# A change to a kernel

A Trainium2 kernel in raw Bass. Each change is traced through the code before it is run; then its result is given, and at the end why.

## The inputs

From the reference program:

~~~python
D_MODEL = 2048
BATCH = 1
SEQ = 256
DEPTH = 1
CONV_CH = 1024
CONV_K = 31
N_HEADS = 8
QK_NOPE = 128
QK_ROPE = 64
V_HEAD = 128
QK_HEAD = QK_NOPE + QK_ROPE
Q_LORA = 768
KV_LORA = 512
ATTN_CH = N_HEADS * V_HEAD
MIX_WIDTH = CONV_CH + ATTN_CH
IN_COLS = 2 * CONV_CH + Q_LORA + KV_LORA + QK_ROPE
ROPE_THETA = 10000.0
Q_BLOCK = 128
D_FF = ((8 * D_MODEL // 3 + 255) // 256) * 256
EPS = 1e-6
MIX_WIDTH_2 = D_MODEL
HEAD_DIM = 128
ATTN_WIDTH = MIX_WIDTH_2 // 2
ATTN_HEADS = ATTN_WIDTH // HEAD_DIM
KV_HEADS = 2
GQA_GROUP = ATTN_HEADS // KV_HEADS
WINDOW = 128
ATTN_BLOCK = 128
GLA_WIDTH = MIX_WIDTH_2 - ATTN_WIDTH
GLA_HEADS = 4
GLA_KEY_WIDTH = GLA_WIDTH // 2
GLA_DK = GLA_KEY_WIDTH // GLA_HEADS
GLA_DV = GLA_WIDTH // GLA_HEADS
GLA_DECAY_RANK = 16
GLA_GATE_NORMALIZER = 16.0
GLA_CHUNK = 64
D_FF_2 = 5632
CONV_WIDTH = 3
NORM_EPS = 1e-6
IN_TOTAL = sum(IN_WIDTHS)
_drawn_inputs = setup_inputs
def setup_inputs(seed=0):
    out = dict(first_inputs(seed))
    for name, value in second_inputs(seed + 1).items():
        if name != "x":
            out[name + "_2"] = value
    return out
def setup_inputs(seed=0):
    import zlib
    import numpy as np
    out = dict(_drawn_inputs(seed))
    spreads = {}
    factors = {'conv_ln_b': 3.958,
     'norm1_g_2': 5.277,
     'attn_q_norm_g_2': 8.0,
     'attn_k_norm_g_2': 8.0,
     'attn_sink_2': 8.0,
     'gla_ba_fwd_2': 7.547,
     'gla_ba_bwd_2': 7.451,
     'gla_out_norm_g_2': 8.0,
     'norm2_g_2': 5.915,
     'conv_b_2': 6.333}
    for name, (base, spread) in spreads.items():
        noise = np.random.default_rng([zlib.crc32(name.encode()), seed]).standard_normal(out[name].shape)
        drawn = base * np.exp(spread * noise) if base else spread * noise
        out[name] = __import__('jax').numpy.asarray(drawn.astype(out[name].dtype))
    for name, factor in factors.items():
        out[name] = (out[name] * factor).astype(out[name].dtype)
    return out
~~~

## The kernel

This version passes the check below. Parts that the changes do not touch are left out, as marked.

~~~python
from contextlib import ExitStack
import numpy as np
import concourse.bass as bass
from concourse import mybir
F32 = mybir.dt.float32
F32R = mybir.dt.float32r
I32 = mybir.dt.int32
ALU = mybir.AluOpType
ACT = mybir.ActivationFunctionType
X = mybir.AxisListType.X
P = 128
SEQ = 256
# ... lines 13 to 15 left out
NB = 512
EPS = 1e-6
RING = 4
# ... lines 19 to 33 left out
DFF = 5632
FC = DFF // P
FB = DFF // NB
# ... lines 37 to 39 left out
GH, DK, DV, RANK, CHUNK = 4, 128, 256, 16, 64
# ... lines 41 to 54 left out
SHAPES = []
def _phase(blocks, tiles, width):
    start = len(SHAPES)
    SHAPES.extend([(kc, width(b)) for b in range(blocks) for kc in tiles])
# ... lines 59 to 71 left out
T_FF1 = _phase(2 * FB, [2] * 8, lambda b: NB)
# ... lines 73 to 78 left out
T_FF2 = _phase(2 * FB, [2] * 8, lambda b: NB)
# ... lines 80 to 84 left out
SUM_AT = {(0, 6): 0, (0, 8): 1, (0, 11): 2, (0, 14): 3, (0, 16): 4,
          (1, 6): 5, (1, 8): 6, (1, 10): 7, (1, 13): 8, (1, 15): 9, (1, 18): 10, (2, 12): 11}
SUM_PAIRS = [7, 10, 13, 15, 17] + [7, 9, 12, 14, 16, 3, 18]
SUMS1 = len(SEVEN[0])
def seven_count(q, p):
    return sum(len(SEVEN[i]) for i in range(q)) + sum(i < p for i in SEVEN[q])
def sum_index(q, p):
    return SUM_PAIRS.index(p) if q == 0 else SUM_PAIRS.index(p, SUMS1)
def dn_tile(q, p, b):
# ... lines 94 to 99 stand in the diff
F_XT1, F_LAT, F_MIX1, F_XT2, F_FF1 = 0, 8, 13, 21, 29
F_XT3 = F_FF1
F_MIX2, F_XT4 = F_XT3 + 8, F_XT3 + 16
def tp_bank(F):
    return 4 + (F + (2 if F >= F_XT3 else 0)) % 4
GAINS = [("pre_mix_norm", KD), ("q_norm", QC), ("kv_norm", KVC), ("conv_b", CC), ("conv_ln_g", CC),
         ("conv_ln_b", CC), ("conv_out_norm", CC), ("attn_out_norm", CC), ("pre_ffn_norm", KD),
         ("norm1_g_2", KD), ("norm2_g_2", KD)]
# ... lines 108 to 113 left out
def build(nc, a, out):
    ctx = ExitStack()
    with ctx:
# ... lines 117 to 123 left out
        def sem(name):
            return ctx.enter_context(nc.semaphore(name))
# ... lines 126 to 130 left out
        raw = sb("raw", [P, RING, 2, NB])
        w_hi = sb("w_hi", [P, RING, 2, NB], F32R)
        w_lo = sb("w_lo", [P, RING, 2, NB], F32R)
# ... lines 134 to 202 left out
        prod_s = stage[:, 1].rearrange("p c s -> p (c s)").rearrange("p (t n) -> p t n", t=TOK)
        raw_s = gate_s
        prod_T = stage[:, 2]
        cg, cval = stage[:, 1], stage[:, 2]
        a_s = attn1[:, :, 0:NB]
        sg_s = attn1[:, :, NB:2 * NB]
        kpe = attn1[:, :, 0:3 * ROPE]
        pos = kpeT[:, 0, 0:TOK].bitcast(I32)
# ... lines 211 to 216 stand in the diff
            sem("params_landed"), sem("late_landed"), sem("grow_landed"), sem("out_landed"))
        rows_landed = sem("rows_landed")
        ident_ready, consts_ready, masks_ready = sem("ident_ready"), sem("consts_ready"), sem("masks_ready")
        rows_T, gains_ready = sem("rows_T"), sem("gains_ready")
        dve_step, act_step, pool_step = sem("dve_step"), sem("act_step"), sem("pool_step")
        ms_ready, rstd_ready, sq_done = sem("ms_ready"), sem("rstd_ready"), sem("sq_done")
        u_ready, cu_ready, cu_free = sem("u_ready"), sem("cu_ready"), sem("cu_free")
        conv_first, conv_tap = sem("conv_first"), sem("conv_tap")
        trig_arg, trig_abs, trig_done = sem("trig_arg"), sem("trig_abs"), sem("trig_done")
        at_T, at_qk, at_S, at_max, at_exp, at_PT, at_pT, at_PV, at_out = (
            sem("at_T"), sem("at_qk"), sem("at_S"), sem("at_max"), sem("at_exp"), sem("at_PT"), sem("at_pT"),
            sem("at_PV"), sem("at_out"))
        rope_ready, kpe_ready = sem("rope_ready"), sem("kpe_ready")
        qpe_half, qpe_T, qpe_copied = sem("qpe_half"), sem("qpe_T"), sem("qpe_copied")
        ln_mm, ln_dve, ln_act = sem("ln_mm"), sem("ln_dve"), sem("ln_act")
        mix_conv, conv_hi, y_ready = sem("mix_conv"), sem("conv_hi"), sem("y_ready")
        conv_silu, ln_centre, ln_square = sem("conv_silu"), sem("ln_centre"), sem("ln_square")
        first_hi, first_chunk = sem("first_hi"), sem("first_chunk")
        first_half, row_sq0 = sem("first_half"), sem("row_sq0")
        row_sq, row_y, x_new = sem("row_sq"), sem("row_y"), sem("x_new")
        ct_center, ct_free, cg_silu, prod_ready, aT_hi_ready, aT_ready, conv2_step = (
            sem("ct_center"), sem("ct_free"), sem("cg_silu"), sem("prod_ready"),
            sem("aT_hi_ready"), sem("aT_ready"), sem("conv2_step"))
        gate_turned, value_turned = sem("gate_turned"), sem("value_turned")
        comb_ready, comb_hi, comb_split, comb_used = sem("comb_ready"), sem("comb_hi"), sem("comb_split"), sem("comb_used")
        sums_ready, sums_hi, sums_split = sem("sums_ready"), sem("sums_hi"), sem("sums_split")
        ff_sums_ready, ff_sums_hi, ff_sums_split = sem("ff_sums_ready"), sem("ff_sums_hi"), sem("ff_sums_split")
        ff_ready, ff_hi, ff_split, ff_used = sem("ff_ready"), sem("ff_hi"), sem("ff_split"), sem("ff_used")
        ff_copied, ff_step, ff_added, ff_value = sem("ff_copied"), sem("ff_step"), sem("ff_added"), sem("ff_value")
        first_copied, extra_free, extra_in = sem("first_copied"), sem("extra_free"), sem("extra_in")
        turned, turn_rounded, turn_split = sem("turned"), sem("turn_rounded"), sem("turn_split")
        gl_mm, gl_act, gl_dve = sem("gl_mm"), sem("gl_act"), sem("gl_dve")
        fac_diff, fac_exp, fac_ready = sem("fac_diff"), sem("fac_exp"), sem("fac_ready")
        g_AT, g_at, g_KT, g_kt, g_SS, g_st, g_O, g_o = (
            sem("g_AT"), sem("g_at"), sem("g_KT"), sem("g_kt"), sem("g_SS"), sem("g_st"), sem("g_O"), sem("g_o"))
        mix2_ready, gate2_ready = sem("mix2_ready"), sem("gate2_ready")
        qk_normed, at_sum, half_added = sem("qk_normed"), sem("at_sum"), sem("half_added")
# ... lines 254 to 260 left out
        def a_sum(k, i):
            hi, lo = sum_slot(k)
            return hi[:, i, :], lo[:, i, :]
# ... lines 264 to 271 left out
        w_in2, w_out2, w_up2, w_down2 = (chunks(a["w_in_2"]), chunks(a["w_out_2"]), chunks(a["w_up_2"]),
# ... lines 273 to 276 left out
        def cols(n, w=NB):
            return bass.ts(n, w)
        def in_sbuf(eng, B, base=0):
            eng.wait_ge(gemm_free[B % 2], base + B // 2 + 1)
# ... lines 281 to 294 left out
        def _(sp):
            x_in = a["x"][0].rearrange("(t p) n -> p t n", p=P)
            def gain_loads(lo, hi):
                n = sum(k for _, k in GAINS[1:lo])
                for name, k in GAINS[lo:hi]:
                    sp.dma_start(rows[n:n + k, 0, :], a[name].rearrange("o (c p) -> (o c) p", p=P)).then_inc(params_landed, 16)
                    n += k
            def conv_loads():
                taps = a["conv_w"][0].rearrange("k (c p) -> (k c) p", p=P)
                sp.dma_start(rows[:, 1, :], taps[0:P, :]).then_inc(params_landed, 16)
                sp.dma_start(rows[0:TAPS * CC - P, 2, :], taps[P:TAPS * CC, :]).then_inc(params_landed, 16)
# ... lines 306 to 308 left out
                sp.dma_start(rows[0:2 * FC, 6, :], a["conv_b_2"].rearrange("o (c p) -> (o c) p", p=P)).then_inc(params_landed, 16)
            def other_loads():
                sp.dma_start(invf[:], a["inv_freq"].to_broadcast([P, 96])).then_inc(params_landed, 16)
                sp.dma_start(pos, a["positions"].rearrange("o (t p) -> p (o t)", p=P),
                             allow_slow_non_contiguous=True).then_inc(params_landed, 16)
                sp.dma_start(sinkb[:], a["attn_sink_2"].to_broadcast([P, HEADS])).then_inc(params_landed, 16)
            def load(c0, step, w, k0, at):
                kc, width = SHAPES[c0]
                s = c0 % RING
                if c0 >= RING:
                    sp.wait_ge(lo_ready, c0 - RING + 1 + step)
                sp.dma_start(raw[:, s, :kc, :width], w[:, k0:k0 + kc, at]).then_inc(raw_landed[s], 16)
            def load_block(c0, step, w, tiles, at):
                k0 = 0
                for n, kc in enumerate(tiles):
                    load(c0 + n, step, w, k0, at)
                    k0 += kc
            def load_gate(b, n):
                c0 = T_IN1 + 8 * b + n
                s = c0 % RING
                if c0 >= RING:
                    sp.wait_ge(lo_ready, c0 - RING + 1)
                for i in range(2):
                    at = i * CONV + b * GW
                    sp.dma_start(raw[:, s, :, cols(i, GW)], w_in[:, 2 * n:2 * n + 2, at:at + GW]).then_inc(raw_landed[s], 16)
            for n in range(2):
                sp.dma_start(x_sb[:, :, cols(n, GW)], x_in[:, :, cols(n, GW)]).then_inc(x_landed[n], 16)
                load_gate(0, n)
            for n in range(1, 4):
                sp.dma_start(x_sb[:, :, cols(n)], x_in[:, :, cols(n)]).then_inc(x_landed[n + 1], 16)
# ... lines 339 to 351 left out
            for b in range(3):
                load_block(T_IN1 + 8 * (GATES + b), 0, w_in, [2] * 8, slice(2 * CONV + b * LATW, 2 * CONV + (b + 1) * LATW))
            for b in range(3):
                load_block(T_UQ + 3 * b, 0, w_uq, [2] * 3, cols(b))
            for b in range(4):
                load_block(T_UKV + 2 * b, 0, w_ukv, [2] * 2, cols(b))
            for g, (n, i) in enumerate(OUT1_TILES):
                load(T_OUT1 + g, 0, w_out, CC * (1 - g // 16) + 2 * i, cols(n))
                if g == 9:
                    sp.wait_ge(at_T, HEADS)
                    sp.dma_start(grow_out[:], a["post_mix_norm"].to_broadcast([P, DM])).then_inc(grow_landed, 16)
            def ff1(j):
                load_block(T_FF1, 16 * j, w_gate, [2] * 8, cols(j))
                load_block(T_FF1 + 8, 16 * j, w_up, [2] * 8, cols(j))
            ff1(0)
            with sp.Fori(1, FF1_LAST + 1) as j:
                load_block(T_FF1, 16 * j, w_gate, [2] * 8, cols(j))
                for n in range(8):
                    load(T_FF1 + 8 + n, 16 * j, w_up, 2 * ((n + 7) % 8), cols(j))
            with sp.Fori(FF1_LAST + 1, FB) as j:
                ff1(j)
            def group_loads(q, w, n0):
                for p, b in dn_order():
                    load(dn_tile(q, p, b), 0, w, 2 * p, cols(n0 + b))
            group_loads(0, w_down, 0)
            for n in range(2):
                load_block(T_DN1B + 24 * n, 0, w_down, DN_TILES, cols(2 + n))
            for b, n in enumerate(B2_ORDER):
                load_block(T_IN2 + 8 * b, 0, w_in2, [2] * 8, slice(n * W2, (n + 1) * W2))
                if b == 0:
                    sp.wait_ge(row_y, 8)
                    for i, name in enumerate(("attn_q_norm_g_2", "attn_k_norm_g_2")):
                        sp.dma_start(gqk[:, i, :], a[name].to_broadcast([P, HD])).then_inc(late_landed, 16)
                    sp.dma_start(gla_g[:], a["gla_out_norm_g_2"].to_broadcast([P, DV])).then_inc(late_landed, 16)
                    for d, name in enumerate(("fwd", "bwd")):
                        sp.dma_start(wa2[0:RANK, d, :], a[f"gla_wa2_{name}_2"][0]).then_inc(late_landed, 16)
                        sp.dma_start(wa2[RANK:RANK + 1, d, :], a[f"gla_ba_{name}_2"]).then_inc(late_landed, 16)
            for g in range(16):
                load(T_OUT2 + g, 0, w_out2, CC + 2 * (g % 4), cols(g // 4))
            for g, (b, i) in enumerate(OUT2_TILES):
                load(T_OUT2 + 16 + g, 0, w_out2, 2 * PAIR_ORDER[i], cols(b))
            for n in range(8):
# ... lines 394 to 401 stand in the diff
                sp.wait_ge(row_y, 9 + n)
                sp.dma_start(out[0, :, cols(n)].rearrange("(t p) n -> p t n", p=P), x_sb[:, :, cols(n)])\
                  .then_inc(out_landed, 16)
            sp.wait_ge(row_y, 11)
            sp.dma_start(out[0, 0:P, 2 * NB:], x_sb[:, 0, 2 * NB:]).then_inc(out_landed, 16)
            for n in range(2, 4):
                sp.wait_ge(row_y, 10 + n)
                sp.dma_start(out[0, P:2 * P, cols(n)], x_sb[:, 1, cols(n)]).then_inc(out_landed, 16)
            sp.wait_ge(out_landed, 16 * 5)
        R = {}
# ... lines 412 to 419 left out
        def r_of(tensor, name, lo=0, n=None):
            at, k = R[name]
            return tensor[:, at + lo:at + lo + (k - lo if n is None else n)]
        @block.gpsimd
        def _(pool):
# ... lines 425 to 437 left out
            for d, (m, c) in enumerate([(-1, 1), (1, -1)]):
# ... lines 439 to 449 left out
            def rotate(part):
# ... lines 451 to 463 left out
                pool.tensor_tensor(x1, r3, r2, ALU.subtract)
                pool.tensor_tensor(x2, r4, r1, ALU.add).then_inc(rope_ready, 1)
                pool.wait_ge(rope_ready, part + 2)
            pool.wait_ge(consts_ready, 2)
            for n, name in enumerate(R_ORDER):
                pool.wait_ge(ms_ready, n + 1)
                k = R[name][1]
                pool.tensor_tensor(r_of(rstd, name), r_of(ms, name), minus_half[:, 0:k],
                                   ALU.pow).then_inc(rstd_ready, 1)
                if name in ("k", "qa"):
                    rotate([q[0] for q in QK_PARTS].index(name))
# ... lines 475 to 480 stand in the diff
                kc, width = SHAPES[c0]
                s = c0 % RING
                pe.wait_ge(lo_ready, c0 + 1 + step)
                for k in range(kc):
                    if k == 1 and second:
                        second()
                    for t in range(TOK):
                        o = banks(t, width)
                        first, last = start and k == 0, stop and k == kc - 1
                        xh, xl = A[0][:, k0 + k, t * P:(t + 1) * P], A[1][:, k0 + k, t * P:(t + 1) * P]
                        wh, wl = w_hi[:, s, k, :width], w_lo[:, s, k, :width]
                        pe.matmul(o, xh, wh, start=first, stop=False)
                        pe.matmul(o, xh, wl, start=False, stop=False)
                        mm = pe.matmul(o, xl, wh, start=False, stop=last)
                mm.then_inc(tile_used, 1)
            def gemm_by_half(c0, step, A, k0, kcs, banks, start):
                for t in range(TOK):
                    k = k0
                    for n, kc in enumerate(kcs):
                        s = (c0 + n) % RING
                        if t == 0:
                            pe.wait_ge(lo_ready, c0 + n + 1 + step)
                        for i in range(kc):
                            o = banks(t, NB)
                            first, last = start and n == 0 and i == 0, n == len(kcs) - 1 and i == kc - 1
                            xh, xl = A[0][:, k, t * P:(t + 1) * P], A[1][:, k, t * P:(t + 1) * P]
                            wh, wl = w_hi[:, s, i, :], w_lo[:, s, i, :]
# ... lines 508 to 515 left out
            def pair(p):
                return lambda t, width: ps[:, 2 * p + t, :width]
            H = (hT_hi, hT_lo)
# ... lines 519 to 526 left out
            def with_fills(c0, F, src, ready, banks):
# ... lines 528 to 530 left out
                for n in range(8):
                    if n == 0:
                        pe.wait_ge(first_chunk, 1 if F == F_XT2 else 2)
                        gemm_tile(c0, 0, H, 0, banks, True, False, lambda: pe.wait_ge(tp_free, F + 1))
# ... lines 535 to 583 left out
            def in1_tiles(lo, hi):
                for g in range(lo, hi):
                    b, n = divmod(g, 8)
                    if n == 0 and b >= 2:
                        pe.wait_ge(gemm_free[b % 2], b // 2)
# ... lines 589 to 601 left out
            def up_tiles(lo, hi):
                for g in range(lo, hi):
                    b, n = divmod(g, 3)
                    B = 7 + b
                    if n == 0:
                        pe.wait_ge(gemm_free[B % 2], B // 2)
# ... lines 608 to 668 left out
            def ukv_tile(g):
                b, n = divmod(g, 2)
                B = 10 + b
                if n == 0:
                    pe.wait_ge(gemm_free[B % 2], B // 2)
                pe.wait_ge(tp_free, F_LAT + 4 + n)
                gemm_tile(T_UKV + g, 0, L, QC + 2 * n, pair(B % 2), n == 0, n == 1)
            def out1_tile(g):
                n, i = OUT1_TILES[g]
                half = g // 16
                if i == 0 and half == 0:
                    pe.wait_ge(gemm_free[n % 2], 7 + n // 2)
                if i == 0 and half == 1 and n < 2:
                    pe.wait_ge(gemm_free[n], 9)
# ... lines 683 to 754 left out
            def ff_tiles(c0, step, p, lo, hi):
                for n in range(lo, hi):
                    gemm_tile(c0 + n, step, H, 2 * n, pair(p), n == 0, n == 7)
# ... lines 758 to 764 left out
            def ff_seven(j):
# ... lines 766 to 771 left out
                pe.wait_ge(lo_ready, c + 1 + step)
                three(ps[:, 4, :], a11, b11, True, True)
                three(ps[:, 0, :], a12, b21, False, True).then_inc(tile_used, 1)
                pe.wait_ge(gemm_free[1], G_FF1 + j)
                pe.wait_ge(lo_ready, c + 2 + step)
# ... lines 777 to 783 left out
            def ff_value_tile(n, j):
                c = T_FF1 + 8 + n
                pe.wait_ge(lo_ready, c + 1 + 16 * j)
# ... lines 787 to 793 left out
            with pe.Fori(1, FF1_LAST + 1) as j:
                pe.wait_ge(gemm_free[0], G_FF1 + j)
# ... lines 796 to 800 left out
            with pe.Fori(FF1_LAST + 1, FB) as j:
                pe.wait_ge(gemm_free[0], G_FF1 + j)
                ff_tiles(T_FF1, 16 * j, 0, 0, 8)
                pe.wait_ge(gemm_free[1], G_FF1 + j)
                ff_tiles(T_FF1 + 8, 16 * j, 1, 0, 8)
            A = (aT_hi, aT_lo)
            pe.wait_ge(gemm_free[0], G_FF1 + FB)
# ... lines 808 to 815 left out
            def dn_seven(q, p):
# ... lines 817 to 819 left out
                pe.wait_ge(lo_ready, ca + 1)
                three(dn_extra(q, 0), a_half(p, 0, 0), in_ring(ca, 0), first, last)
                three(dn_bank(q, 0, 0), a_half(p, 1, 0), in_ring(ca, 1), False, False).then_inc(tile_used, 1)
                pe.wait_ge(lo_ready, cb + 1)
# ... lines 824 to 836 left out
            for p, b in dn_order():
                if (p, b) == (0, 1):
                    pe.wait_ge(gemm_free[1], G_FF1 + FB)
                if (p, b) == (DN_PAIRS - 2, 0):
                    pe.wait_ge(turn_split, FB)
# ... lines 842 to 850 left out
            def in2_tiles(lo, hi):
                for g in range(lo, hi):
                    b, n = divmod(g, 8)
                    if n == 0:
                        pe.wait_ge(gemm_free[b % 2], G_IN2 + b // 2)
# ... lines 856 to 1034 left out
            pe.wait_ge(gemm_free[0], G_FF2)
            for g in range(32):
# ... lines 1037 to 1049 left out
                if g < 16:
# ... lines 1051 to 1054 left out
                    if i == 0 and b == 1:
                        pe.wait_ge(gemm_free[1], G_FF2)
# ... lines 1057 to 1066 left out
                        else:
                            pe.wait_ge(x_new, 16 + b + 1)
                if 27 <= g < 31:
                    x4_fill(g - 27)
                gemm_tile(T_OUT2 + g, 0, H, k0, pair(b % 2), i == 0, i == 3)
            for n in range(8):
                pe.wait_ge(tp_free, F_XT4 + n + 1)
                gemm_tile(T_FF2 + n, 0, H, 2 * XT4_ORDER[n], pair(0), n == 0, n == 7)
                if n < 4:
# ... lines 1076 to 1085 stand in the diff
                    for b in range(2):
                        for p in range(DN_PAIRS - 2, DN_PAIRS):
                            c = dn_tile(2, p, b)
                            if t == 0:
                                pe.wait_ge(lo_ready, c + 1)
                            three(dn_bank(2, t, b), a_half(p, 0, t), in_ring(c, 0), False, False)
                            mm = three(dn_bank(2, t, b), a_half(p, 1, t), in_ring(c, 1), False, p == DN_PAIRS - 1)
                            if t == 1:
                                mm.then_inc(tile_used, 1)
                        if t == 0:
                            mm.then_inc(first_half, 1)
            for q in (1, 2):
                for p, b in dn_order():
                    if q == 1 and (p, b) == (0, 1):
                        pe.wait_ge(gemm_free[1], G_FF2 + FB)
                    if q == 1 and (p, b) == (DN_PAIRS - 2, 0):
                        pe.wait_ge(aT_ready, FB)
# ... lines 1103 to 1110 left out
        def _(act):
            done = [0]
            def split_hi(c0, step):
                kc, width = SHAPES[c0]
                s = c0 % RING
                act.wait_ge(raw_landed[s], landed(c0, step))
                if c0 >= RING:
                    act.wait_ge(tile_used, c0 - RING + 1 + step)
                act.activation(w_hi[:, s, :kc, :width], raw[:, s, :kc, :width], ACT.Copy).then_inc(hi_ready, 1)
            def hi_upto(n):
                for g in range(done[0], n):
                    split_hi(g, 0)
                done[0] = max(done[0], n)
            def hi_tiles(c0, step, lo, hi):
                for g in range(c0 + lo, c0 + hi):
                    split_hi(g, step)
# ... lines 1127 to 1131 left out
            def fill_hi(F, dst, k, gain=None, apart=False):
                act.wait_ge(tp_ready, F + 1)
                b = tp_bank(F)
                for i in range(2):
# ... lines 1136 to 1138 left out
                    ins = act.activation(dst[:, k + i, :], ps[:, b, i * SEQ:(i + 1) * SEQ], ACT.Copy,
                                         **({"scale": gains[:, at:at + 1]} if gain else {}))
# ... lines 1141 to 1147 left out
            act.activation(gains[:, 0:KD], ps[:, 0, 0:KD], ACT.Copy).then_inc(gains_ready, 1)
            act.wait_ge(gains_ready, 1)
            for n in range(8):
                fill_hi(F_XT1 + n, hT_hi, 2 * n, ("pre_mix_norm", 2 * n))
                if n == 7:
                    act.wait_ge(rows_T, 2)
                    act.activation(gains[:, KD:G_ROWS], ps[:, 2, NB - G_ROWS + KD:NB], ACT.Copy)
                    act.activation(convw[:], ps[:, 2, 0:TAPS * CC], ACT.Copy).then_inc(gains_ready, 1)
                    act.wait_ge(rows_T, 3)
                    act.activation(conv2[:].rearrange("p k c -> p (k c)"), ps[:, 3, 0:8 * FC], ACT.Copy).then_inc(gains_ready, 1)
# ... lines 1158 to 1167 left out
            def scaled(B, gend, dst, name, at, width, func=ACT.Copy, free=True):
# ... lines 1169 to 1171 left out
                ins.then_inc(gemm_free[B % 2], 1)
            def gate_evac(b):
# ... lines 1174 to 1179 left out
                for t in range(TOK):
                    ins = act.activation(sg_s[:, t, at:at + GW], ps[:, 2 * (b % 2) + t, GW:2 * GW], ACT.Sigmoid,
                                         scale=r_of(rstd, "x0", t, 1))
                ins.then_inc(gemm_free[b % 2], 1)
            def cu_evac(b):
                act.wait_ge(cu_ready, b + 1)
                act.activation(uT[:, 2 * b:2 * b + 2, TAPS - 1:], ps[:, 6 + b % 2, :].rearrange("p (c s) -> p c s", c=2),
                               ACT.Copy).then_inc(cu_free, 1)
# ... lines 1188 to 1205 left out
            def z1_block(b):
                act.wait_ge(tile_used, T_IN1 + 8 * (b + 5))
                for t in range(TOK):
                    ins = act.activation(z1[:, t, b * 448:(b + 1) * 448], ps[:, 2 * (b % 2) + t, :448], ACT.Copy,
                                         scale=r_of(rstd, "x0", t, 1))
                ins.then_inc(gemm_free[b % 2], 1)
# ... lines 1212 to 1233 left out
            def attn1_qk(h):
# ... lines 1235 to 1237 left out
                act.activation(qkT[:, h % 2].rearrange("p i s -> p (i s)"), ps[:, 4, :], ACT.Copy).then_inc(at_qk, 1)
# ... lines 1239 to 1246 left out
            def attn1_pT(h):
# ... lines 1248 to 1250 left out
                act.activation(att1_p[:, h % 2, :], ps[:, 6, 0:3 * P], ACT.Copy).then_inc(at_pT, 1)
            def attn1_out(h):
                act.wait_ge(at_PV, h + 1)
                act.wait_ge(at_sum, h + 1)
                for t in range(TOK):
                    ins = act.activation(attn1[:, t, h * VD:(h + 1) * VD], ps[:, 7, t * P:(t + 1) * P], ACT.Copy,
                                         scale=asum[:, h % 2, 1, t:t + 1])
# ... lines 1258 to 1263 left out
            def qpe_copy(half, bank):
                act.wait_ge(qpe_T, half + 1)
                act.activation(qpeT[:, 2 * half:2 * half + 2, :].rearrange("p k s -> p (k s)"), ps[:, bank, :],
                               ACT.Copy).then_inc(qpe_copied, 1)
# ... lines 1268 to 1271 left out
            for s in range(SLOTS):
                if 0 <= s - 1 < HEADS:
                    attn1_qk(s - 1)
                if s == 0:
                    act.wait_ge(kpe_ready, 2)
                    act.activation(kpeT[:].rearrange("p e s -> p (e s)"), ps[:, 5, :], ACT.Copy).then_inc(kpe_ready, 1)
# ... lines 1278 to 1383 left out
            def silu1(j):
# ... lines 1385 to 1387 left out
                ins.then_inc(gemm_free[0], 1)
            def turn_hi(j):
                act.wait_ge(turned, j + 1)
                act.activation(aT_hi_flat[:, bass.ts(j, 4 * SEQ)], prod_T.rearrange("p c s -> p (c s)"),
                               ACT.Copy).then_inc(turn_rounded, 1)
# ... lines 1393 to 1397 left out
            act.activation(ff_s_hi[:], ff_sums[:], ACT.Copy).then_inc(ff_sums_hi, 1)
            with act.Fori(1, FF1_LAST + 1) as j:
                hi_tiles(T_FF1, 16 * j, 0, 8)
                c = T_FF1 + 8
                act.wait_ge(raw_landed[c % RING], landed(c, 16 * j))
                act.wait_ge(tile_used, c - RING + 1 + 16 * j)
                act.activation(w_hi[:, c % RING, 1, :], raw[:, c % RING, 1, :], ACT.Copy).then_inc(hi_ready, 1)
                turn_hi(j - 1)
                for i in range(2):
                    act.wait_ge(ff_ready, 2 * j - 1 + i)
                    act.activation(ff_comb_hi[:, 2 * i:2 * i + 2, :], ff_comb[:, 2 * i:2 * i + 2, :], ACT.Copy).then_inc(ff_hi, 1)
                hi_tiles(T_FF1, 16 * j, 9, 13)
                act.wait_ge(ff_used, j)
                act.activation(ff_comb[:, 0, :], ps[:, 4, :], ACT.Copy).then_inc(ff_copied, 1)
                hi_tiles(T_FF1, 16 * j, 13, 15)
                act.wait_ge(gemm_free[1], G_FF1 + j)
# ... lines 1414 to 1416 left out
            with act.Fori(FF1_LAST + 1, FB) as j:
# ... lines 1418 to 1420 left out
                act.wait_ge(gemm_free[1], G_FF1 + j)
# ... lines 1422 to 1427 left out
            def second_chunk_hi(c):
                s = c % RING
                act.wait_ge(raw_landed[s], landed(c, 0))
                act.wait_ge(tile_used, c - RING + 1)
                act.activation(w_hi[:, s, 1, :], raw[:, s, 1, :], ACT.Copy).then_inc(hi_ready, 1)
            def sums_round(k):
# ... lines 1434 to 1436 left out
                act.activation(sum_slot(k)[0], sum_work(k)[1][:], ACT.Copy).then_inc(sums_hi, 1)
            def comb_round(n):
                for i in range(2):
                    act.wait_ge(comb_ready, 2 * n + i + 1)
                    act.activation(w_comb_hi[:, 2 * i:2 * i + 2, :], w_comb[:, 2 * i:2 * i + 2, :], ACT.Copy).then_inc(comb_hi, 1)
            def group_hi(q):
                for p, b in dn_order():
# ... lines 1444 to 1454 left out
                    if (p, b) == (SEVEN[q][-1] + 3, 0):
                        act.wait_ge(comb_used, 2 * seven_count(q, p))
                        act.activation(w_comb[:, 0, :], dn_extra(q, 0), ACT.Copy).then_inc(first_copied, 1)
# ... lines 1458 to 1475 left out
            def z2_block(p):
                n = B2_ORDER[p]
                act.wait_ge(tile_used, T_IN2 + 8 * (p + 1))
                for t in range(TOK):
                    ins = act.activation(z2[:, t, n * W2:(n + 1) * W2], ps[:, 2 * (p % 2) + t, :W2], ACT.Copy,
                                         scale=r_of(rstd, "x2", t, 1))
                ins.then_inc(gemm_free[p % 2], 1)
# ... lines 1483 to 1488 left out
            act.activation(lrT[0:RANK].rearrange("p d s -> p (d s)"), ps[0:RANK, 4, :], ACT.Copy).then_inc(gl_act, 1)
# ... lines 1490 to 1516 left out
            for d in range(2):
# ... lines 1518 to 1524 left out
                act.activation(fac[:, d, 3], fac[:, d, 3], ACT.Exp, scale=-S16).then_inc(fac_exp, 1)
# ... lines 1526 to 1530 left out
            for i in range(2):
                act.activation(qT2[:, 2 * i:2 * i + 2, :], ps[:, 4 + i, :].rearrange("p (h s) -> p h s", h=2), ACT.Copy,
                               scale=float(DK) ** -0.5)
# ... lines 1534 to 1550 left out
            def k_copy(h):
# ... lines 1552 to 1554 left out
                act.activation(ktok[:].rearrange("p d t k -> p (d t k)"), ps[:, 5, :], ACT.Copy).then_inc(g_kt, 1)
# ... lines 1556 to 1565 left out
            def split_copy(F, pair_at, bank, after=None):
# ... lines 1567 to 1569 left out
                act.activation(hT_hi[:, 2 * pair_at:2 * pair_at + 2, :], ps[:, bank, :].rearrange("p (c s) -> p c s", c=2),
                               ACT.Copy).then_inc(tp_hi, 1)
            for g in range(43, 80):
# ... lines 1573 to 1583 left out
                if g == 76:
                    act.wait_ge(kpe_ready, 4)
                    act.activation(kaT[:].rearrange("p g s -> p (g s)"), ps[:, 6, :], ACT.Copy).then_inc(kpe_ready, 1)
# ... lines 1587 to 1590 left out
            for g in range(32):
# ... lines 1592 to 1596 left out
                if g % 4 == 2 and g // 4 < 4:
# ... lines 1598 to 1601 left out
                    act.activation(att2_q[:, p % 2].rearrange("p k s -> p (k s)"), ps[:, 4, :], ACT.Copy).then_inc(at_qk, 1)
# ... lines 1603 to 1605 left out
                if g % 2 == 1:
                    i = (g - 5) // 2
                    if 0 <= i < HEADS:
# ... lines 1609 to 1611 left out
                        act.activation(att2_p[:, i % 2].rearrange("p k s -> p (k s)"), ps[:, 6, :], ACT.Copy).then_inc(at_pT, 1)
# ... lines 1613 to 1616 left out
                    if 0 <= i < HEADS:
# ... lines 1618 to 1623 left out
                        for t in range(TOK):
                            ins = act.activation(att2_s[:, e, t, :], ps[:, 5, t * SEQ:(t + 1) * SEQ], ACT.Exp,
                                                 bias=amax[:, e, t, 2:3], scale=float(HD) ** -0.5,
# ... lines 1627 to 1629 left out
                if g % 2 == 0 and 0 <= i < HEADS:
# ... lines 1631 to 1633 left out
                    for t in range(TOK):
                        ins = act.activation(z2[:, t, h * HD:(h + 1) * HD],
                                             ps[:, 7, e * SEQ + t * HD:e * SEQ + (t + 1) * HD], ACT.Copy,
                                             scale=asum[:, e, 1, t:t + 1])
# ... lines 1638 to 1640 left out
                hi_upto(min(T_OUT2 + g + 2, T_FF2))
            for n in range(3, 8):
                if n >= 4:
                    act.wait_ge(tile_used, T_FF2)
                fill_hi(F_XT4 + n, hT_hi, 2 * XT4_ORDER[n], ("norm2_g_2", 2 * XT4_ORDER[n]))
                hi_upto(T_FF2 + n + 1)
            x_squares(20, lambda t: y_out[:, t * DM:(t + 1) * DM], "x3", T_FF2)
            act.wait_ge(rstd_ready, r_count("x3"))
            def copy2(j, half):
                act.wait_ge(tile_used, T_FF2 + 8 + 8 * half + 16 * j)
                for t in range(TOK):
                    ins = act.activation(raw_s[:, t, :], ps[:, 2 * half + t, :], ACT.Copy, scale=r_of(rstd, "x3", t, 1))
                ins.then_inc(gemm_free[half], 1)
            def center2(j, half, val=val_T):
                act.wait_ge(value_turned if half else gate_turned, j + 1)
                dst = cg if half == 0 else cval
                for c in range(4):
                    k = 4 * j + c + FC * half
                    src = val[:, c, :] if half else gate_T[:, c, :]
                    ins = act.activation(dst[:, c, :], src, ACT.Identity, scale=conv2[:, 1, bass.ts(k, 1)], bias=conv2[:, 3, bass.ts(k, 1)])
                    if c % 2:
                        ins.then_inc(ct_center, 1)
            def silu2(j):
                act.wait_ge(ct_free, 2 * j + 1)
                act.activation(cg[:], cg[:], ACT.Silu).then_inc(cg_silu, 1)
            def hidden_hi(j):
                act.wait_ge(prod_ready, j + 1)
                act.activation(aT_hi_flat[:, bass.ts(j, 4 * SEQ)], cg[:].rearrange("p c s -> p (c s)"), ACT.Copy)\
                   .then_inc(aT_hi_ready, 1)
# ... lines 1670 to 1688 stand in the diff
            hi_upto(T_DN2 + 3)
            copy2(FB - 1, 1)
            hi_upto(T_DN2 + 6)
            silu2(FB - 1)
            hi_upto(T_DN2 + 8)
            center2(FB - 1, 1, val_end)
            hi_upto(T_DN2 + 11)
            hidden_hi(FB - 1)
            hi_upto(T_DN2 + 12)
            for q in (1, 2):
                group_hi(q)
        @block.vector
        def _(dve):
            done = [0]
            count = [0]
            def split_lo(c0, step):
                kc, width = SHAPES[c0]
                s = c0 % RING
                dve.wait_ge(hi_ready, c0 + 1 + step)
                dve.tensor_tensor(w_lo[:, s, :kc, :width], raw[:, s, :kc, :width],
                                  w_hi[:, s, :kc, :width].bitcast(F32), ALU.subtract).then_inc(lo_ready, 1)
            def lo_upto(n):
                for g in range(done[0], n):
                    split_lo(g, 0)
                done[0] = max(done[0], n)
            def lo_tiles(c0, step, lo, hi):
                for g in range(c0 + lo, c0 + hi):
                    split_lo(g, step)
            def step(ins):
                count[0] += 1
                ins.then_inc(dve_step, 1)
                dve.wait_ge(dve_step, count[0])
            def fill_lo(F, hi, lo, k, gain=None, apart=0):
                b = tp_bank(F)
                for i in range(2):
# ... lines 1724 to 1730 left out
                    h = hi[:, k + i, :].bitcast(F32)
                    if gain:
                        at = G_AT[gain[0]] + gain[1] + i
                        ins = dve.scalar_tensor_tensor(out=lo[:, k + i, :], in0=src, scalar=gains[:, at:at + 1],
                                                       in1=h, op0=ALU.mult, op1=ALU.subtract)
                    else:
                        ins = dve.tensor_tensor(lo[:, k + i, :], src, h, ALU.subtract)
# ... lines 1738 to 1740 left out
            def mean_sq(name, width, src=None):
                dve.tensor_scalar(r_of(ms, name), r_of(ss, name) if src is None else src, 1.0 / width, EPS, ALU.mult,
# ... lines 1743 to 1747 left out
            def turn_strips(dst, src, lo, hi):
                for n in range(lo, hi):
# ... lines 1750 to 1760 left out
            def gate_u(b):
                in_sbuf(dve, b)
                u = a_s[:, :, cols(b % 2, GW)]
                dve.tensor_tensor(u, u, sg_s[:, :, cols(b % 2, GW)], ALU.mult).then_inc(u_ready, 1)
# ... lines 1765 to 1875 left out
            def attn1_lo(h):
                dve.wait_ge(tp_hi, F_MIX1 + h + 1)
                at = G_AT["attn_out_norm"] + h
                dve.scalar_tensor_tensor(out=hT_lo[:, CC + h, :], in0=ps[:, 7, SEQ:2 * SEQ], scalar=gains[:, at:at + 1],
                                         in1=hT_hi[:, CC + h, :].bitcast(F32), op0=ALU.mult,
                                         op1=ALU.subtract).then_inc(tp_free, 1)
# ... lines 1882 to 2024 left out
            def product(j):
                dve.wait_ge(gemm_free[0], G_FF1 + 1 + j)
# ... lines 2027 to 2030 left out
                ins.then_inc(gemm_free[1], 1)
            aT_hi_flat = aT_hi[:].rearrange("p c s -> p (c s)")
            aT_lo_flat = aT_lo[:].rearrange("p c s -> p (c s)")
            def turn_lo(j):
                dve.wait_ge(turn_rounded, j + 1)
                dve.tensor_tensor(aT_lo_flat[:, bass.ts(j, 4 * SEQ)], prod_T.rearrange("p c s -> p (c s)"),
                                  aT_hi_flat[:, bass.ts(j, 4 * SEQ)].bitcast(F32),
                                  ALU.subtract).then_inc(turn_split, 1)
            def ff_sums_all():
# ... lines 2040 to 2046 left out
                dve.tensor_tensor(s4, a12, s2, ALU.subtract).then_inc(ff_sums_ready, 1)
                dve.wait_ge(ff_sums_hi, 1)
                dve.tensor_tensor(ff_s_lo[:], ff_sums[:], ff_s_hi[:].bitcast(F32), ALU.subtract).then_inc(ff_sums_split, 1)
            def ff_combine(j):
# ... lines 2051 to 2056 left out
                dve.tensor_tensor(t3, raw[:, sb_, 1, :], raw[:, sb_, 0, :], ALU.subtract).then_inc(ff_ready, 1)
                dve.wait_ge(ff_ready, 2 * j - 1)
                dve.tensor_tensor(t2, raw[:, sb_, 1, :], t1, ALU.subtract).then_inc(ff_step, 1)
                dve.wait_ge(ff_step, 3 * j - 2)
                dve.tensor_tensor(t4, raw[:, sa, 1, :], t2, ALU.subtract).then_inc(ff_ready, 1)
            def ff_combine_rest(j):
                c = T_FF1 + 8
                dve.wait_ge(hi_ready, c + 1 + 16 * j)
                dve.tensor_tensor(w_lo[:, c % RING, 1, :], raw[:, c % RING, 1, :], w_hi[:, c % RING, 1, :].bitcast(F32),
                                  ALU.subtract).then_inc(lo_ready, 1)
                for i in range(2):
                    dve.wait_ge(ff_hi, 2 * j - 1 + i)
                    dve.tensor_tensor(ff_comb_lo[:, 2 * i:2 * i + 2, :], ff_comb[:, 2 * i:2 * i + 2, :],
                                      ff_comb_hi[:, 2 * i:2 * i + 2, :].bitcast(F32), ALU.subtract).then_inc(ff_split, 1)
# ... lines 2071 to 2089 left out
            def ff_turn(j, after, seven):
# ... lines 2091 to 2094 left out
                for n in range(4):
                    lo_tiles(T_FF1, 16 * j, 3 + n, 4 + n)
                    if n == 0:
                        dve.wait_ge(gemm_free[1], G_FF1 + j)
# ... lines 2099 to 2126 left out
            for n in range(4):
                lo_upto(T_DN1 + 4 + n)
                if n == 0:
                    dve.wait_ge(gemm_free[1], G_FF1 + FB)
# ... lines 2131 to 2134 left out
            def second_chunk_lo(c):
                s = c % RING
                dve.wait_ge(hi_ready, c + 1)
                dve.tensor_tensor(w_lo[:, s, 1, :], raw[:, s, 1, :], w_hi[:, s, 1, :].bitcast(F32),
                                  ALU.subtract).then_inc(lo_ready, 1)
            def sums(k):
# ... lines 2141 to 2149 left out
                dve.tensor_tensor(s4, a12, s2, ALU.subtract).then_inc(sums_ready, 1)
            def sums_rest(k):
                dve.wait_ge(sums_hi, k + 1)
                hi, lo = sum_slot(k)
                dve.tensor_tensor(lo, sum_work(k)[1][:], hi.bitcast(F32), ALU.subtract).then_inc(sums_split, 1)
            def combine(q, p):
                n = seven_count(q, p)
                sa, sb_ = dn_tile(q, p, 0) % RING, dn_tile(q, p, 1) % RING
                for b in range(2):
                    c = dn_tile(q, p, b)
                    dve.wait_ge(raw_landed[c % RING], landed(c, 0))
# ... lines 2161 to 2164 left out
                dve.tensor_tensor(t3, raw[:, sb_, 1, :], raw[:, sb_, 0, :], ALU.subtract).then_inc(comb_ready, 1)
# ... lines 2166 to 2169 left out
                dve.tensor_tensor(t4, raw[:, sa, 1, :], t2, ALU.subtract).then_inc(comb_ready, 1)
            def comb_rest(n):
                for i in range(2):
                    dve.wait_ge(comb_hi, 2 * n + i + 1)
                    dve.tensor_tensor(w_comb_lo[:, 2 * i:2 * i + 2, :], w_comb[:, 2 * i:2 * i + 2, :],
                                      w_comb_hi[:, 2 * i:2 * i + 2, :].bitcast(F32), ALU.subtract).then_inc(comb_split, 1)
# ... lines 2176 to 2368 left out
            def split_rest(F, pair_at, bank):
                dve.wait_ge(tp_hi, F + 1)
                dve.tensor_tensor(hT_lo[:, 2 * pair_at:2 * pair_at + 2, :], ps[:, bank, :].rearrange("p (c s) -> p c s", c=2),
                                  hT_hi[:, 2 * pair_at:2 * pair_at + 2, :].bitcast(F32), ALU.subtract).then_inc(tp_free, 1)
# ... lines 2373 to 2377 left out
            for g in range(32):
# ... lines 2379 to 2417 left out
                lo_upto(min(T_OUT2 + g + 2, T_FF2))
            fill_lo(F_XT4 + 3, hT_hi, hT_lo, 2 * XT4_ORDER[3], ("norm2_g_2", 2 * XT4_ORDER[3]))
            lo_upto(T_FF2 + 1)
            half_add(T_OUT2 + 32, 1, x_new)
            for n in range(4, 8):
                lo_upto(T_FF2 + n - 1)
                fill_lo(F_XT4 + n, hT_hi, hT_lo, 2 * XT4_ORDER[n], ("norm2_g_2", 2 * XT4_ORDER[n]))
            lo_upto(T_FF2 + 10)
            dve.wait_ge(sq_done, 11)
            mean_sq("x3", DM)
            lo_upto(T_FF2 + 12)
            dve.wait_ge(gemm_free[0], G_FF2 + 1)
            for n in range(4):
                lo_upto(T_FF2 + 13 + n)
                ins = turn_strips(gate_T[:], raw_s, 4 * n, 4 * n + 4)
            ins.then_inc(gate_turned, 1)
            def value_strips(j, dst, n):
                if n == 0:
                    dve.wait_ge(gemm_free[1], G_FF2 + 1 + j)
# ... lines 2437 to 2456 left out
                                                       scalar=conv2[:, 2, bass.ts(k, 1)], in1=dst[:, c, 0:SEQ - 1],
                                                       op0=ALU.mult, op1=ALU.add)
                ins.then_inc(ct_free, 1)
            def product2(j):
                dve.wait_ge(cg_silu, j + 1)
                dve.wait_ge(ct_free, 2 * j + 2)
                dve.tensor_tensor(cg[:], cg[:], cval[:], ALU.mult).then_inc(prod_ready, 1)
            def hidden_lo(j):
# ... lines 2465 to 2481 stand in the diff
                dve.wait_ge(ct_free, 2 * j)
                for n in range(4):
                    lo_tiles(T_FF2, 16 * j, 12 + n, 13 + n)
                    ins = turn_strips(gate_T[:], raw_s, 4 * n, 4 * n + 4)
                ins.then_inc(gate_turned, 1)
            done[0] = T_DN2
            lo_upto(T_DN2 + 2)
            taps2(FB - 1, 0)
            for n in range(4):
                lo_upto(T_DN2 + 4 + n)
                value_strips(FB - 1, val_end, n)
            lo_upto(T_DN2 + 8)
            taps2(FB - 1, 1, val_end)
            product2(FB - 1)
            lo_upto(T_DN2 + 12)
            hidden_lo(FB - 1)
            def half_row(q, t, b):
                x = x_sb[:, t, cols(2 * q - 2 + b)]
# ... lines 2500 to 2535 left out
~~~

## The check

Each version is built for the chip and then run in the instruction-level simulator with its race detector on. The run must end, and the outputs must be finite and agree with the reference within bounds. A version can fail by a data race, a semaphore race, a deadlock, NaN or inf, wrong values, a read of memory that it has not written, or a refusal by the build. The simulator fills memory that was never written with NaN and refuses most reads of bytes that still belong to an earlier tile. The race detector takes semaphore waits and drains, with what follows from them, as order. Queue order serves between TensorE's matmuls and transposes, except in the row-tile case below; on another engine it does not order a compute instruction's write after an earlier compute instruction's read, whatever the distance. It also counts as data races, when nothing orders them, two engines on one PSUM bank and 32-partition quadrant, reads included; two matmuls from different row tiles of one tiling mode into one bank and quadrant; and two Pool instructions in which different Q7 cores both read or both write the same 16 partitions, the cores being counted from each operand's start partition. A wait on an engine's compute instruction covers its earlier compute instructions. Most reads of SBUF or PSUM bytes last written under another tensor's name are refused, padding included.

## Change 1, to the kernel above

~~~diff
--- before.py
+++ after.py
@@ -94,6 +94,7 @@
     return DN_GROUP[q] + (2 * b + p if p < 2 else 2 * p + b)
 def dn_order():
     return [(0, 0), (1, 0), (0, 1), (1, 1)] + [(p, b) for p in range(2, DN_PAIRS) for b in range(2)]
+ADDED = [4, 6, 9, 11]
 G_FF1 = 9
 G_IN2 = G_FF1 + FB
 G_FF2 = G_IN2 + 5
@@ -211,6 +212,8 @@
         raw_landed = [sem(f"raw_landed{s}") for s in range(RING)]
         hi_ready, lo_ready, tile_used = sem("hi_ready"), sem("lo_ready"), sem("tile_used")
         gemm_free = [sem("gemm_free0"), sem("gemm_free1")]
+        negated = sem("negated")
+        lo_added = [sem(f"lo_added{s}") for s in range(RING)]
         tp_ready, tp_hi, tp_free = sem("tp_ready"), sem("tp_hi"), sem("tp_free")
         x_landed = [sem(f"x_landed{n}") for n in range(5)]
         params_landed, late_landed, grow_landed, out_landed = (
@@ -394,8 +397,10 @@
                 load(T_FF2 + n, 0, w_up2, 2 * XT4_ORDER[n], cols(0))
             load_block(T_FF2 + 8, 0, w_up2, [2] * 8, cols(FB))
             with sp.Fori(1, FB) as j:
-                load_block(T_FF2, 16 * j, w_up2, [2] * 8, cols(j))
-                load_block(T_FF2 + 8, 16 * j, w_up2, [2] * 8, cols(j + FB))
+                for n in range(16):
+                    if n - RING in ADDED:
+                        sp.wait_ge(lo_added[n % RING], 16 * j)
+                    load(T_FF2 + n, 16 * j, w_up2, 2 * (n % 8), cols(j + FB * (n // 8)))
             for q in (1, 2):
                 group_loads(q, w_down2, 2 * q - 2)
             for n in range(2):
@@ -475,6 +480,10 @@
                 if name == "qc":
                     rotate(2)
                     rotate(3)
+            with pool.Fori(1, FB) as j:
+                for i, n in enumerate(ADDED):
+                    pool.wait_ge(negated, 4 * j - 3 + i)
+                    pool.dma_start(w_lo[:, n % RING], raw[:, n % RING], accum_op=ALU.add).then_inc(lo_added[n % RING], 16)
         @block.tensor
         def _(pe):
             def gemm_tile(c0, step, A, k0, banks, start, stop, second=None):
@@ -1076,10 +1085,12 @@
                     x4_fill(n + 4)
             ff_tiles(T_FF2 + 8, 0, 1, 0, 8)
             with pe.Fori(1, FB) as j:
-                pe.wait_ge(gemm_free[0], G_FF2 + j)
-                ff_tiles(T_FF2, 16 * j, 0, 0, 8)
-                pe.wait_ge(gemm_free[1], G_FF2 + j)
-                ff_tiles(T_FF2 + 8, 16 * j, 1, 0, 8)
+                for half in range(2):
+                    pe.wait_ge(gemm_free[half], G_FF2 + j)
+                    for n in range(8 * half, 8 * half + 8):
+                        if n in ADDED:
+                            pe.wait_ge(lo_added[n % RING], 16 * j)
+                        gemm_tile(T_FF2 + n, 16 * j, H, 2 * (n % 8), pair(half), n % 8 == 0, n % 8 == 7)
             pe.wait_ge(gemm_free[0], G_FF2 + FB)
             def dn2_last():
                 for t in range(TOK):
@@ -1670,19 +1681,24 @@
             hi_upto(T_FF2 + 11)
             copy2(0, 0)
             hi_upto(T_FF2 + 16)
+            def up2_hi(j, lo, hi):
+                for n in range(lo, hi):
+                    split_hi(T_FF2 + n, 16 * j)
+                    if n in ADDED:
+                        act.activation(w_lo[:, n % RING], raw[:, n % RING], ACT.Copy, scale=-1.0).then_inc(negated, 1)
             with act.Fori(1, FB) as j:
-                hi_tiles(T_FF2, 16 * j, 0, 2)
+                up2_hi(j, 0, 2)
                 center2(j - 1, 0)
-                hi_tiles(T_FF2, 16 * j, 2, 3)
+                up2_hi(j, 2, 3)
                 copy2(j - 1, 1)
-                hi_tiles(T_FF2, 16 * j, 3, 6)
+                up2_hi(j, 3, 6)
                 silu2(j - 1)
-                hi_tiles(T_FF2, 16 * j, 6, 8)
+                up2_hi(j, 6, 8)
                 center2(j - 1, 1)
-                hi_tiles(T_FF2, 16 * j, 8, 11)
+                up2_hi(j, 8, 11)
                 copy2(j, 0)
                 hidden_hi(j - 1)
-                hi_tiles(T_FF2, 16 * j, 11, 16)
+                up2_hi(j, 11, 16)
             done[0] = T_DN2
             hi_upto(T_DN2 + 2)
             center2(FB - 1, 0)
@@ -2465,17 +2481,23 @@
                 dve.wait_ge(aT_hi_ready, j + 1)
                 dve.tensor_tensor(aT_lo_flat[:, bass.ts(j, 4 * SEQ)], cg[:].rearrange("p c s -> p (c s)"),
                                   aT_hi_flat[:, bass.ts(j, 4 * SEQ)].bitcast(F32), ALU.subtract).then_inc(aT_ready, 1)
+            def up2_lo(j, lo, hi):
+                for n in range(lo, hi):
+                    if n in ADDED:
+                        dve.engine_nop().then_inc(lo_ready, 1)
+                    else:
+                        split_lo(T_FF2 + n, 16 * j)
             with dve.Fori(1, FB) as j:
-                lo_tiles(T_FF2, 16 * j, 0, 2)
+                up2_lo(j, 0, 2)
                 taps2(j - 1, 0)
-                lo_tiles(T_FF2, 16 * j, 2, 3)
+                up2_lo(j, 2, 3)
                 for n in range(4):
-                    lo_tiles(T_FF2, 16 * j, 3 + n, 4 + n)
+                    up2_lo(j, 3 + n, 4 + n)
                     value_strips(j - 1, val_T, n)
-                lo_tiles(T_FF2, 16 * j, 7, 8)
+                up2_lo(j, 7, 8)
                 taps2(j - 1, 1)
                 product2(j - 1)
-                lo_tiles(T_FF2, 16 * j, 8, 12)
+                up2_lo(j, 8, 12)
                 hidden_lo(j - 1)
                 dve.wait_ge(gemm_free[0], G_FF2 + 1 + j)
                 dve.wait_ge(aT_ready, j)
~~~

### Trace

1. The hunks in order:
 - `ADDED = [4, 6, 9, 11]` names four of the 16 tiles of each FF2 trip.
 - New semaphores: `negated`, and `lo_added[0..3]` for the ring slots.
 - SP: the FF2 loop loads tile by tile, with `lo_added[n % RING]` awaited when `n - RING in ADDED`.
 - Pool: a loop of accumulating DMAs, `raw[:, n % RING]` into `w_lo[:, n % RING]`.
 - PE: FF2 tiles in `ADDED` also wait on `lo_added`; banks stay `pair(half)`.
 - ACT: `up2_hi` writes `w_lo[:, n % RING]` with scale -1 and increments `negated`.
 - DVE: `up2_lo` replaces the subtraction of added tiles by `engine_nop` with a `lo_ready` increment.

2. Arithmetic of the idea. `w_lo` is F32R, so `act.activation(w_lo..., raw..., ACT.Copy, scale=-1.0)` rounds -raw to F32R, which is -w_hi by sign symmetry. Adding raw gives raw - w_hi, the value that `split_lo` stored. The idea is sound, provided that the slot is the tile's slot.

3. Engine of the DMA. It accumulates and goes from F32 to F32R. The Trainium skill's DMA page gives accumulate and cast to SWDGE only, and says a float32r destination always casts. Pool is the SWDGE issuer, so the engine is right. Whether one DMA may do both the Trainium skill does not say; this stays a small open risk of refusal.

4. DMA completion. Each slot has its own semaphore and gains 16 once per trip, since 4, 6, 9, 11 modulo 4 are 0, 2, 1, 3. After trip j the value is 16j: 16 at j=1, 80 at j=5, 160 at j=10. Waits are `16 * j`, so the full increment is always demanded. `negated` gains 4 per trip: Pool waits 4j-3+i, so 1..4 at j=1 and 37..40 at j=10. The counts agree.

5. Question: which slot does tile n use? `split_hi`, `gemm_tile` and `load` use `s = c0 % RING` with c0 = T_FF2 + n + 16j at j=0 form, that is `(T_FF2 + n) % 4`. The new lines use `n % RING`. They agree only if T_FF2 is a multiple of 4.

6. T_FF2 from the printed loads. Tile counts must be consecutive from 0, because `lo_ready` is awaited at c0+1 and grows by one per tile.
 - IN1: `z1_block` waits `T_IN1 + 8 * (b + 5)` after latent block b, so there are 4 gate blocks and 3 latent blocks, 56 tiles.
 - UQ: `load_block(T_UQ + 3 * b, 0, w_uq, [2] * 3, ...)` for 3 blocks, 9 tiles.
 - UKV: 4 blocks of 2, 8 tiles. OUT1: n in 0..3, halves at `g // 16`, 8 k-tiles of pairs per column block, 32 tiles.
 - T_FF1 = 56 + 9 + 8 + 32 = 105. FF1: 2 * 11 * 8 = 176, ending at 281.
 - DN1: 44 chunks make 22 pairs, two column blocks, 44 tiles, ending at 325.
 - DN1B: stride 24, two blocks, 48 tiles, ending at 373.
 - IN2: 10 blocks of 8 (the loops run to 80), ending at 453.
 - OUT2: `range(16)` and another 16 (`range(32)` on PE), ending at 485.
 So T_FF2 = 485 and 485 % 4 = 1. Every phase except UQ is a multiple of 4, so the remainder 1 comes from its 9 tiles. The definition lines of the phases are partly left out, but the SP loads fix these counts.

7. Consequence at j=1. Tile 4 has c = 489 at base, slot 1 (each trip adds 16, which keeps slots). ACT's `split_hi(T_FF2 + 4, 16)` fills `w_hi[:, 1]` from `raw[:, 1]`. The next line reads `raw[:, 0]` and writes `w_lo[:, 0]`. Slot 0 belongs to tile 3 (c = 488). Likewise n=6 touches slot 2, which is tile 5's; n=9 touches slot 1, tile 8's; n=11 touches slot 3, tile 10's. Each time the target is the slot of the previous tile, which is not an added one.

8. Is that write ordered against the accesses of tile 3? DVE runs `split_lo(T_FF2 + 3, 16)`: it waits `hi_ready` for tile 3 and writes `w_lo[:, 0]`. ACT goes on from tile 3's `hi_ready` to tile 4, whose only waits are `raw_landed[1]` and `tile_used` at c - 3, meaning tile 0 has been consumed. `tile_used` for tile 0 implies nothing about DVE's tile 3 subtraction. So ACT's negation and DVE's subtraction both write `w_lo[:, 0]` with no order between them.

9. Can another wait order them? In the ACT loop `copy2(j - 1, 1)` stands before `up2_hi(j, 3, 6)`, so it precedes both splits. `silu2(j - 1)` comes after tile 5. On DVE, `value_strips` follows tile 3's subtraction, and its waiters come later on ACT. Between the tile 3 and tile 4 splits ACT waits on nothing that DVE does after tile 3. The race is not closed.

10. Further overlaps. PE reads `w_lo[:, 0]` for tile 3 after `lo_ready` alone, since 3 is not in `ADDED`; the Pool DMA into that slot waits only for `negated`. That read is unordered with the ACT write and with the DMA. SP's reuse of raw slot 0 by tile 7 waits only for `lo_ready` of tile 3, since 7 - 4 = 3 is not in `ADDED`; the DMA reading `raw[:, 0]` is unordered with that load too.

11. Values. Tile 4's own `w_lo[:, 1]` is never written in the trip and keeps the previous tile's low part, a finite number. That gives a small error; it is behind the race, and no unwritten memory appears.

12. Progress. `negated` depends on ACT, whose waits on `tile_used` concern earlier tiles; `lo_added` depends on Pool after `negated`. SP waits for tile 8's load on `lo_added[0]`, which comes from tile 4, and PE likewise. No cycle appears. The `engine_nop` increments `lo_ready` without a `hi_ready` wait, but for an added tile PE's `lo_added` wait follows `negated`, which follows that tile's `hi_ready` on ACT.

13. Weighing. The slot index is off by one on every trip, and the first meeting is at j=1 between ACT's negation for tile 4 and tile 3's accesses in slot 0. A data race is the forecast. Refusal of the accumulating DMA is the lesser alternative, and wrong values come later.

Verdict before the run: it fails with a data race (chance of passing: 4 in 100).

### Result

The version failed with a data race.

~~~text
RaceCondition: Single-core race (core 0)
WRITE(w_lo) without proper synchronization with prior op WRITE(w_lo) which is DVE instruction #1581, but this WRITE is only synchronized with DVE instructions through #1570.
Prior Instruction I-13947 : DVE TensorTensor wait:S[hi_ready]>=R[DVE_tmp_13944] out=[dt.float32r@w_lo_set:[[4096, 128], [1, 1024]]] in=[dt.float32@raw_set:[[4096, 128], [1, 1024]], dt.float32@w_hi_set:[[4096, 128], [1, 1024]]] op=AluOpType.subtract  update:S[lo_ready]++1
Current Instruction I-10892 : ACT Activation out=[dt.float32r@w_lo_set:[[4096, 128], [1, 1024]]] in=[dt.float32@raw_set:[[4096, 128], [1, 1024]], 0, -1, 0] func=ActivationFunctionType.Copy  update:S[negated]++1
~~~

## Trying a fix

Steps 5 to 8 found this: T_FF2 is 1 modulo 4, so the ACT negation I-10892 indexes `n % RING` and overwrites the previous tile's `w_lo`, while DVE subtraction I-13947 (#1581) is uncovered. The SP, Pool, PE and ACT lines need slot `(T_FF2 + n) % RING`.

~~~diff
--- before.py
+++ after.py
@@ -400,5 +400,5 @@
                 for n in range(16):
                     if n - RING in ADDED:
-                        sp.wait_ge(lo_added[n % RING], 16 * j)
+                        sp.wait_ge(lo_added[(T_FF2 + n) % RING], 16 * j)
                     load(T_FF2 + n, 16 * j, w_up2, 2 * (n % 8), cols(j + FB * (n // 8)))
             for q in (1, 2):
@@ -484,5 +484,6 @@
                 for i, n in enumerate(ADDED):
                     pool.wait_ge(negated, 4 * j - 3 + i)
-                    pool.dma_start(w_lo[:, n % RING], raw[:, n % RING], accum_op=ALU.add).then_inc(lo_added[n % RING], 16)
+                    s = (T_FF2 + n) % RING
+                    pool.dma_start(w_lo[:, s], raw[:, s], accum_op=ALU.add).then_inc(lo_added[s], 16)
         @block.tensor
         def _(pe):
@@ -1090,5 +1091,5 @@
                     for n in range(8 * half, 8 * half + 8):
                         if n in ADDED:
-                            pe.wait_ge(lo_added[n % RING], 16 * j)
+                            pe.wait_ge(lo_added[(T_FF2 + n) % RING], 16 * j)
                         gemm_tile(T_FF2 + n, 16 * j, H, 2 * (n % 8), pair(half), n % 8 == 0, n % 8 == 7)
             pe.wait_ge(gemm_free[0], G_FF2 + FB)
@@ -1686,5 +1687,6 @@
                     split_hi(T_FF2 + n, 16 * j)
                     if n in ADDED:
-                        act.activation(w_lo[:, n % RING], raw[:, n % RING], ACT.Copy, scale=-1.0).then_inc(negated, 1)
+                        s = (T_FF2 + n) % RING
+                        act.activation(w_lo[:, s], raw[:, s], ACT.Copy, scale=-1.0).then_inc(negated, 1)
             with act.Fori(1, FB) as j:
                 up2_hi(j, 0, 2)
~~~

The added tiles then use slots 1, 3, 2 and 0, each once per trip, so the counts of 16 stay. ACT's `tile_used` wait covers the slot's earlier users, and `lo_added` holds back both PE and the reload of `raw`. The main risk left is the accumulating DMA into F32R: a refusal when it runs, or a cast before the add that loses the low part. A hidden ordering fault seems less likely. Chance of passing: 77 in 100.

The patched version passed the check.

The run confirms that the four lines together pass; it tested none alone, and the patched version was not run on a chip. The patch cures the fault and gives up nothing of the change. The try says that all four lines "need" the new slot, which goes too far: only the slots of `w_lo` and `raw` in the ACT and Pool lines had to change. The index of `lo_added` is a label, and in change 1 the SP and PE waits already named the semaphore that Pool's DMA for the same tile incremented. The try's "T_FF2 is 1 modulo 4" rests partly on step 6's left-out definitions, but `(T_FF2 + n) % RING` holds for any remainder. The pass shows values within bounds, not whether the DMA casts before it adds.

## Why change 1 failed

A tile's slot is `c0 % RING` with its full index, as `load`, `split_hi` and `gemm_tile` compute it. Before the change only DVE wrote `w_lo` here, behind `hi_ready`, which follows ACT's `tile_used` wait for the same slot.

A chip would be harmed: the Trainium skill's overview calls unsynchronised concurrent access to one memory a real hazard, and tile 4 can multiply with tile 0's low part.

The trace in hindsight. The forecast was right, and by the real cause. Steps 5 to 9 decided it. Step 6 rests partly on left-out phase definitions, and its last sentence claims too much, since the SP loads alone do not fix the counts. The failure and the patched version's pass together show that the remainder is not 0, but do not fix its value.

Step 11 is false where it says that tile 4's `w_lo[:, 1]` "is never written in the trip": tile 0 has c = 485, slot 1, and its `split_lo` writes there in the same trip. The stale part that tile 4 reads is tile 0's.

Step 3's doubt about refusal closes: the accumulating DMA into F32R built and ran in the patched version. Step 10's further overlaps and step 11's stale read are gone there, since the negation and the DMA now use the tile's own slot, whose readers and next load the SP and PE waits on `lo_added` hold back.

To carry over. When new lines index a ring by a tile's number within its phase, compute the phase's first tile modulo the ring depth and compare the slot with the one that the existing load, split and matmul use.
